# A change to a kernel

A Trainium2 kernel in raw Bass. Each change is traced through the code before it is run; then its result is given, and at the end why.

## The inputs

From the reference program:

~~~python
D_MODEL = 1024
BATCH = 1
SEQ = 512
DEPTH = 1
HEAD_DIM = 64
ATTN_HEADS = 8
ATTN_W = ATTN_HEADS * HEAD_DIM
CONV_W = 256
MEM_HEADS = 4
MEM_W = MEM_HEADS * HEAD_DIM
MIX_W = ATTN_W + CONV_W + MEM_W
N_MEM = 256
DILATED_PATTERNS = ((128, 1), (512, 4), (2048, 16))
ROPE_THETA = 500000.0
ROT_DIM = HEAD_DIM // 4
CONV_K = 31
FFN_CONV_K = 3
D_FF = 2816
IN_COLS = 3 * ATTN_W + 2 * CONV_W + MEM_W
SPLITS = (ATTN_W, 2 * ATTN_W, 3 * ATTN_W, 3 * ATTN_W + 2 * CONV_W)
NORM_EPS = 1e-6
NEG_INF = -1e30
DEPTH_2 = 2
FOX_HEADS = 8
NSA_HEADS = 8
NSA_KV_HEADS = 2
NSA_GROUP = NSA_HEADS // NSA_KV_HEADS
CMP_BLOCK = 32
CMP_STRIDE = 16
CMP_HIDDEN = 4 * HEAD_DIM
SEL_BLOCK = 64
SEL_TOPK = 16
WINDOW = 512
Q_BLOCK = 128
ROPE_DIM = HEAD_DIM // 4
D_FF_2 = 4 * D_MODEL
RMS_EPS = 1e-6
FORGET_BIAS_INIT = 3.0
FORCE_SCORE = 1e6
NEG_BIG = -1e30
FOX_W = FOX_HEADS * HEAD_DIM
NSA_W = NSA_HEADS * HEAD_DIM
KV_W = NSA_KV_HEADS * HEAD_DIM
D_IN = sum(SPLITS_2)
def setup_inputs(seed=0):
    out = dict(first_inputs(seed))
    for name, value in second_inputs(seed + 1).items():
        if name != "x":
            out[name + "_2"] = value
    return out
def setup_inputs(seed=0):
    import zlib
    import numpy as np
    out = dict(_drawn_inputs(seed))
    spreads = {}
    factors = {'mix_norm_g': 6.98,
     'mem_norm_g': 8.0,
     'q_norm_g': 8.0,
     'k_norm_g': 8.0,
     'mq_norm_g': 8.0,
     'mk_norm_g': 8.0,
     'conv_dw_b': 4.167,
     'conv_ln_g': 6.126,
     'conv_ln_b': 7.287,
     'ffn_norm_g': 3.717,
     'ffn_dw_b': 3.722,
     'norm_mix_2': 7.44,
     'b_forget_2': 5.378,
     'cmp_pos_2': 8.0,
     'cmp_b1_2': 8.0,
     'cmp_b2_2': 8.0,
     'norm_mlp_2': 3.831,
     'norm_final_2': 2.867}
    for name, (base, spread) in spreads.items():
        noise = np.random.default_rng([zlib.crc32(name.encode()), seed]).standard_normal(out[name].shape)
        drawn = base * np.exp(spread * noise) if base else spread * noise
        out[name] = __import__('jax').numpy.asarray(drawn.astype(out[name].dtype))
    for name, factor in factors.items():
        out[name] = (out[name] * factor).astype(out[name].dtype)
    return out
~~~

## The kernel

This version passes the check below. Parts that the changes do not touch are left out, as marked.

~~~python
import numpy as np
import concourse.bass as bass
from concourse import mybir
from contextlib import ExitStack
P = 128
S = 512
D = 1024
DC = D // P
HD = 64
NMEM = 256
CONV_K, CONV_W = 31, 256
HALO = CONV_K // 2
FF1, FF2 = 2816, 4096
LAYERS = 2
CMP_LEN, CMP_STEP = 32, 16
NCMP = (S - CMP_LEN) // CMP_STEP + 1
EPS = 1e-6
BIG = 1e30
TT = S // P
RING = 3
SINES_AT = 7
B_IN1, B_OUT1, B_UP1, B_DOWN1 = 0, 22, 30, 74
DOWN1_BLOCKS = 3
B_L = B_DOWN1 + DC * DOWN1_BLOCKS
# ... lines 25 to 28 left out
IN2, TURNS, GATES, BOTH, OUT2, UPDOWN = 0, 7, 31, 47, 55, 63
LAYER_BLOCKS = UPDOWN + 64
# ... lines 31 to 38 left out
PAR, _at = {}, 0
for _n, _w in _PAR:
    PAR[_n] = (_at, _w)
    _at += _w
NPAR = _at
WAKE = 18
EARLY = PAR["ffn_g"][0]
def build(nc, xT, memT, positions, wstream, params, fconst, bconst, lncount, trig2, out):
# ... lines 47 to 50 left out
    with ctx:
        KIB = 1024
        base = 16512
        def at(name, shape, dtype, offset):
            return nc.alloc_sbuf_tensor_at(name, [P, *shape], dtype, offset=base + offset)
        def sem(name):
# ... lines 57 to 62 stand in the diff
        hn_lo = at("hn_lo", [DC, S], f32r, 68 * KIB)
        R = 84 * KIB
        T = R + 88 * KIB
        q1 = at("q1", [4, S], f32, R)
        k1 = at("k1", [4, S], f32, R + 8 * KIB)
        v1 = at("v1", [TT, 512], f32, R + 24 * KIB)
# ... lines 69 to 108 left out
        fgs = at("fgs", [S], f32, R + 53 * KIB + 128)
# ... lines 110 to 120 left out
        cs2 = at("cs2", [2, S], f32, R + 82 * KIB)
# ... lines 122 to 138 left out
        prow = at("prow", [4, S], f32, T)
        pT = at("pT", [4, S], f32, T + 8 * KIB)
        pT2 = at("pT2", [4, S], f32, R + 16 * KIB)
        yrow = at("yrow", [4, S], f32, T)
        yout = at("yout", [DC, S], f32, 52 * KIB)
# ... lines 144 to 151 stand in the diff
        zero = at("zero", [1], f32, Q + 32 + 1024 + 512)
        cols = at("cols", [4, 64], f32, Q + 32)
        cmpc = at("cmpc", [4, TT, 8], f32, Q + 32 + 1024)
        rs = at("rs", [S], f32, Q + 64 + 1024 + 512)
        csc = at("csc", [2, 32], f32, Q + 64 + 1024 + 512 + 2048)
        assert base + Q + 64 + 1024 + 512 + 2048 + 256 <= nc.sbuf_usable_end
# ... lines 158 to 163 stand in the diff
        headsel = bc[:, 5 * P + 4 * 248:].rearrange("p (h n) -> p h n", h=8)
        def pcol(name, i=0, n=1):
            a = PAR[name][0] + i
            return par[:, a:a + n]
        ps = [ctx.enter_context(nc.psum_tensor(f"bank{i}", [P, S], f32)) for i in range(8)]
        w_loaded = [sem(f"w_loaded{i}") for i in range(RING)]
        wake_set, zero_set, w_rounded, w_split, blocks_done = sem("wake_set"), sem("zero_set"), sem("w_rounded"), sem("w_split"), sem("blocks_done")
        x_loaded = [sem(f"x_loaded{n}") for n in range(4)]
        mem_loaded, par_loaded, mask_loaded, pos_loaded, lnc_loaded = (
            sem(n) for n in ("mem_loaded", "par_loaded", "mask_loaded", "pos_loaded", "lnc_loaded"))
        norm_sq, norm_sum, norm_rt, norm_hi, norm_lo = (
            sem(n) for n in ("norm_sq", "norm_sum", "norm_rt", "norm_hi", "norm_lo"))
        par_early, fc_loaded, norm_cols = sem("par_early"), sem("fc_loaded"), sem("norm_cols")
        norm_acc, norm_ri, norm_row = sem("norm_acc"), sem("norm_ri"), sem("norm_row")
        csc_kept, trig_scaled = sem("csc_kept"), sem("trig_scaled")
        rope_split, rot_rounded = sem("rope_split"), sem("rot_rounded")
        rs_kept, rs_applied, rope_in, gated = sem("rs_kept"), sem("rs_applied"), sem("rope_in"), sem("gated")
        act_took, dve_took, dve_chain, act_chain = (
            sem(n) for n in ("act_took", "dve_took", "dve_chain", "act_chain"))
# ... lines 183 to 189 left out
        scored, row_min, row_exp, row_sum, p_scaled, p_turned, p_kept, pv_done = (
            sem(n) for n in ("scored", "row_min", "row_exp", "row_sum", "p_scaled", "p_turned", "p_kept",
# ... lines 192 to 194 left out
        ln_ri, ln_row = sem("ln_ri"), sem("ln_row")
# ... lines 196 to 199 left out
        fg_turned, fg_abs, fg_exp, fg_log, fg_cum, fg_parts = (
            sem(n) for n in ("fg_turned", "fg_abs", "fg_exp", "fg_log", "fg_cum", "fg_parts"))
# ... lines 202 to 208 left out
        trig2_loaded, out_full, out_stored = sem("trig2_loaded"), sem("out_full"), sem("out_stored")
        tiles, taken = [], {"act": 0, "dve": 0, "w1": 0}
# ... lines 211 to 214 left out
        def tile(kind, i, block, n, bank=None):
# ... lines 216 to 234 left out
        LIN = []
# ... lines 236 to 256 left out
        def took(t):
            return {"act": act_took, "dve": dve_took, "w1": w1_took}[tiles[t][5]], tiles[t][6]
# ... lines 259 to 268 left out
        NORM_AFTER = {2: OUT1, 3: DN1, 4: LIN[0]["out"], 5: LIN[0]["down1"], 6: LIN[1]["out"], 7: LIN[1]["down1"]}
# ... lines 270 to 272 left out
        NORM_G = {0: "mix_g", 1: "mem_g", 2: "ffn_g", 3: "norm_mix0", 4: "norm_mlp0", 5: "norm_mix1",
# ... lines 274 to 277 left out
        UN = [(k, p + 4 * r, t) for p in range(4) for both in ((0, 3), (1, 2)) for k in ("sel", "win")
              for t in both for r in range(2)]
        units, FIRST = list(U1), {"b1": 0}
# ... lines 281 to 286 left out
        def width(u):
            kind, _, t = units[u][:3]
            return S if kind == "b1" else NMEM if kind == "mem" else P * (t + 1)
# ... lines 290 to 309 left out
        def group_output(u):
            _, h, t = units[u][:3]
            t2 = units[u + 2][2]
            both, row = ((ya_hi, ya_lo), h // 2) if units[u][0] == "fox" else ((yn_hi, yn_lo), h % 4)
            return [y[:, row, :].rearrange("p (t n) -> p t n", n=P)[:, t:t2 + 1:t2 - t, :] for y in both]
        def turned(u):
            return pT2 if units[u][0] == "fox" and (u - FIRST["fox", units[u][3]]) // 4 % 2 else pT
        def values_read(j):
            if units[j][0] == "sel":
                return pv_sel, sum(1 for v in range(0, j + 1, 4) if units[v][0] == "sel")
            return pv_done, outputs_before(j) + 1
        def outputs_before(u):
            pairs = sum(1 for v in range(0, u, 2) if units[v][0] in ("b1", "mem"))
# ... lines 323 to 328 stand in the diff
            sp.dma_start(w_raw[:, 0, :], wstream[0]).then_inc(w_loaded[0], 16)
            for n in range(4):
                sp.dma_start(x[:, 2 * n:2 * n + 2, :], xT[:, 2 * n:2 * n + 2, :]).then_inc(x_loaded[n], 16)
            for s in range(1, RING):
                sp.dma_start(w_raw[:, s, :], wstream[s]).then_inc(w_loaded[s], 16)
            sp.dma_start(mem_x[:, :, :], memT).then_inc(mem_loaded, 16)
            def load(slot, b, unsplit_before=False):
                if unsplit_before:
                    sp.wait_ge(blocks_done, b + (1 - RING))
                else:
                    sp.wait_ge(w_split, b + (1 - RING))
                sp.dma_start(w_raw[:, slot, :], wstream[b]).then_inc(w_loaded[slot], 16)
# ... lines 341 to 348 left out
            for n, (b0, b1) in enumerate(RUNS):
                b0 = max(b0, SINES_AT)
# ... lines 351 to 368 left out
        def _(pool):
            def split(slot, loads, b, first=False):
                pool.wait_ge(w_loaded[slot], loads * 16)
                if not first:
                    pool.wait_ge(blocks_done, b + (1 - RING))
                nc.gpsimd.tensor_tensor(w_hi[:, slot, :], w_raw[:, slot, :], zeros,
                                        ALU.add).then_inc(w_rounded, 1)
                pool.wait_ge(w_rounded, b + 1)
                nc.gpsimd.tensor_tensor(w_lo[:, slot, :], w_raw[:, slot, :], w_hi[:, slot, :].bitcast(f32),
                                        ALU.subtract).then_inc(w_split, 1)
# ... lines 379 to 381 left out
            zeros = bass.AP(zero[:, :].tensor, zero[:, :].offset, [zero[:, :].ap[0], [0, 1024]])
            pool.wait_ge(zero_set, 1)
            for s in range(RING):
                split(s, 1, s, first=True)
            def split_run(b0, b1):
                with pool.Fori(0, (b1 - b0) // RING) as turn:
                    for j in range(RING):
# ... lines 389 to 396 stand in the diff
                            slot, loads = (b1 + j) % RING, turn * 2 + ((b1 + j) // RING + 1)
                            if j in (0, 3):
                                pool.wait_ge(w_loaded[slot], loads * 16)
                                pool.wait_ge(w_split, turn * 6 + (b1 + j))
                                pool.sem_inc(w_rounded, 1)
                                pool.sem_inc(w_split, 1)
                            else:
                                split(slot, loads, turn * 6 + (b1 + j))
        @block.tensor
        def _(pe):
            last_on_bank = {}
            def linear(t, hi, lo, cols_, chunks, ready=None, first_chunk=0, last=True, base=0, part=None):
                kind, i, block_, n, bank, _, _ = tiles[t]
                c0, c1 = part or (0, chunks)
                if c0 == 0:
                    if bank in last_on_bank:
                        pe.wait_ge(*took(last_on_bank[bank]))
                    last_on_bank[bank] = t
                for c in range(c0, c1):
                    b_, j = block_ + (c + base) // 8, (c + base) % 8
                    if j == 0 or c == 0:
                        pe.wait_ge(w_split, b_ + 1)
                    if ready is not None:
                        pe.wait_ge(ready[0], ready[1] + c + 1)
                    wh, wl = w_hi[:, b_ % RING, j * P:(j + 1) * P], w_lo[:, b_ % RING, j * P:(j + 1) * P]
                    a_h, a_l = hi[:, first_chunk + c, 0:cols_], lo[:, first_chunk + c, 0:cols_]
                    nc.tensor.matmul(ps[bank][:, 0:cols_], wh, a_h, start=c == 0, stop=False)
                    nc.tensor.matmul(ps[bank][:, 0:cols_], wh, a_l, start=False, stop=False)
                    mm = nc.tensor.matmul(ps[bank][:, 0:cols_], wl, a_h, start=False, stop=c == chunks - 1)
                    if last and (j == 7 or c == chunks - 1):
                        mm.then_inc(blocks_done, 1)
            def linear_end(t, hi, lo, half, c0, c1):
                _, _, block_, _, bank, _, _ = tiles[t]
                if half == c0 == 0:
                    pe.wait_ge(*took(last_on_bank[bank]))
                cs_, sums = end_half(half), ps[(bank, 0)[half]]
                for c in range(c0, c1):
                    b_, j = block_ + c // 8, c % 8
                    if half == 0 and j == 0:
                        pe.wait_ge(w_split, b_ + 1)
# ... lines 437 to 454 left out
            def end_spread(half):
                pe.wait_ge(end_ri, half + 1)
                for t in (2 * half, 2 * half + 1):
                    col = ri[:, t:t + 1]
                    mm = nc.tensor.matmul(ps[5 + half][:, t * P:(t + 1) * P],
# ... lines 460 to 465 stand in the diff
                pe.wait_ge(w_split, b_ + 1)
                for c in range(4 * q, 4 * q + 4):
                    rows, j = slice(64 * (c % 2), 64 * (c % 2) + 64), c % 4
                    mm = nc.tensor.matmul(ps[bank][rows, kv * 256:(kv + 1) * 256], cmp_g[:, kv, c, :],
                                          w_raw[:, b_ % RING, j * 256:(j + 1) * 256], start=c < 2, stop=c >= 14)
                mm.then_inc(blocks_done, 1)
# ... lines 472 to 478 left out
            def norm_rows(n):
                pe.wait_ge(norm_acc, adds_before(n + 1))
                if n == 2:
                    pe.wait_ge(qk_final, len(QK))
                else:
                    pe.wait_ge(norm_rt, n)
                nc.tensor.matmul(ps[7][:, :], mean1024, acc[:, :], start=True, stop=True).then_inc(norm_sum, 1)
            def norm_mean_half(n, part, cols_=S):
# ... lines 487 to 495 left out
                src = (sq if n != 1 else sqm)[:, last, :] if part else (acc if n != 1 else accm)[:, :]
# ... lines 497 to 513 left out
            def linear_pair(ta, tb, ready, n=None):
                for c in range(DC):
                    linear(ta, hn_hi, hn_lo, S, DC, ready, part=(c, c + 1))
                    linear(tb, hn_hi, hn_lo, S, DC, part=(c, c + 1))
                    if n is not None and c == 3:
                        norm_rows(n)
            def turn_tile(src, bank, n, rows=P):
                for t in range(n):
                    mm = nc.tensor.transpose(ps[bank][:, t * rows:(t + 1) * rows], src[0:rows, t * P:(t + 1) * P],
                                             ident[0:rows, 0:rows])
                return mm
# ... lines 525 to 534 left out
            def scores(i, u0, freed, n=2):
                kind = units[i][0]
                for u in range(i, i + n):
                    _, h, t = units[u][:3]
                    w = width(u)
                    if u - u0 < 4:
                        pe.wait_ge(*freed[u - u0])
                    elif in_place(u - 4):
                        pe.wait_ge(p_scaled, u - 3)
                    else:
                        pe.wait_ge(row_min if units[u - 4][0] == "b1" else row_exp, u - 3)
                    if kind == "fox":
                        nc.tensor.matmul(s_bank(u)[:, 0:w], headsel[0:96, h, :], c3[0:96, 0:w], start=True, stop=False)
                for u in range(i, i + n):
                    _, h, t = units[u][:3]
                    w = width(u)
                    r = slice(HD * (u % 2), HD * (u % 2) + HD)
                    if kind == "b1":
                        q_, k_ = q1[r, h // 2, t * P:(t + 1) * P], k1[r, h // 2, :]
                    elif kind == "mem":
                        q_, k_ = qm[r, h // 2, t * P:(t + 1) * P], km[r, h // 2, :]
                    elif kind == "fox":
                        q_, k_ = qa[r, h // 2, t * P:(t + 1) * P], ka[r, h // 2, 0:w]
                    else:
                        q_ = qb[r, h % 4, t * P:(t + 1) * P]
                        k_ = ksw[r, 0 if kind == "sel" else 1, 0:w]
                    mm = nc.tensor.matmul(s_bank(u)[:, 0:w], q_, k_, start=kind != "fox", stop=True)
                    mm.then_inc(scored, 1)
            def turn(j, u0):
                for u in (j, j + 1):
                    pe.wait_ge(p_scaled, u + 1)
                    if u - 2 >= u0:
                        pe.wait_ge(p_kept, u - 1)
# ... lines 568 to 570 left out
                    mm.then_inc(p_turned, 1)
            def values(j):
                kind, _, t = units[j][:3]
                n = width(j) // P
                pe.wait_ge(p_kept, j + 2)
# ... lines 576 to 578 left out
                for c in range(n):
                    for u in (j, j + 1):
                        h = units[u][1]
                        rows = slice(HD * (u - j), HD * (u - j) + HD)
# ... lines 583 to 589 left out
            def group_values(j):
                kind, h, t = units[j][:3]
                t2 = units[j + 2][2]
                pe.wait_ge(p_kept, j + 4)
# ... lines 594 to 596 left out
                for c in range(t2 + 1):
                    for r in range(2):
                        first = h * HD if kind == "fox" else 0
                        v_ = keys[:, c, first + r * HD:first + (r + 1) * HD]
                        rows = slice(HD * r, HD * r + HD)
# ... lines 602 to 609 left out
                        mm = nc.tensor.matmul(ps[6][HD * r:HD * r + HD, 0:2 * P], vbd[:, r, (h % 4) * HD:(h % 4 + 1) * HD],
                                              cprobT[:, t:t2 + 1:t2 - t, r * P:(r + 1) * P], start=False, stop=True)
                mm.then_inc(pv_sel if kind == "sel" else pv_done, 1)
            def attend_first(u1, freed):
                for j in range(0, u1 + 4, 4):
# ... lines 615 to 623 stand in the diff
                        values(j - 2)
                    if j < u1:
                        turn(j, 0)
                    for n in range(j, j + 4):
                        between1(n)
            def attend(u0, un, freed, gate_tiles, mix):
# ... lines 630 to 653 left out
                pe.wait_ge(c_kept, TT * (LIN_OF[u0] + 1))
# ... lines 655 to 687 left out
            def between1(i):
                if i == 4:
                    pe.wait_ge(ln_ri, 1)
                    for t in range(TT):
                        col = lni[:, t:t + 1]
                        mm = nc.tensor.matmul(ps[3][:, t * P:(t + 1) * P],
                                              bass.AP(col.tensor, col.offset, [col.ap[0], [0, P]]), ident,
                                              start=True, stop=True)
                    mm.then_inc(ln_row, 1)
            def compressed_scores(u0, t):
# ... lines 698 to 703 left out
                for pair in range(4):
                    both = ps[3][:, 0:8 * NCMP].rearrange("p (g s n) -> p g s n", g=2, s=4)[:, :, pair, :]
# ... lines 706 to 717 left out
            for i in range(len(IN1) + 2):
# ... lines 719 to 746 left out
                if 0 <= i - 1 < len(IN1):
# ... lines 748 to 760 left out
                    if t in TURNED:
# ... lines 762 to 766 left out
                        turn_tile(vt1[:, TURNED[t] % 2, :], 6, w // P).then_inc(v_turned, 1)
                if 0 <= i - 2 < len(IN1) and IN1[i - 2] in QK:
# ... lines 769 to 775 left out
                    turn_tile(tmp[:, 2, :], 7, tokens(t) // P).then_inc(qk_row, 1)
# ... lines 777 to 791 left out
            for l in range(LAYERS):
# ... lines 793 to 797 left out
                def finish(m):
# ... lines 799 to 806 left out
                    if kind == "v":
                        pe.wait_ge(*took(t))
                        pe.wait_ge(v_kept, v_done)
                        turn_tile(sq[:, v_done % 2, :], 6, TT).then_inc(v_turned, 1)
                        v_done += 1
                for i in range(len(jobs) + 2):
                    if i == 0:
                        pe.wait_ge(mask_loaded, 16)
                    if i < len(jobs) and tiles[jobs[i]][0] == "w1":
                        if tiles[jobs[i]][1] == 0:
                            pe.wait_ge(norm_rt, 4 + 2 * l)
                        if tiles[jobs[i]][1] % 2 == 0:
# ... lines 819 to 825 stand in the diff
                        pe.wait_ge(*took(jobs[i - 3]))
                        pe.wait_ge(fg_parts, l + 1)
                        scores(FIRST["fox", l], FIRST["fox", l], first_free)
                        linear(jobs[i], hn_hi, hn_lo, S, DC, part=(4, DC))
                    elif i < len(jobs) - 1 and i > 2 and tiles[jobs[i - 1]][0] == "w1":
                        linear(jobs[i], hn_hi, hn_lo, S, DC, part=(0, 4))
                        finish(i - 2)
                        linear(jobs[i], hn_hi, hn_lo, S, DC, part=(4, DC))
                    elif i in (15, 25):
# ... lines 835 to 838 left out
                        linear(jobs[i], hn_hi, hn_lo, S, DC, part=(4, DC))
                    elif 1 < i < len(jobs):
                        linear(jobs[i], hn_hi, hn_lo, S, DC)
                        if tiles[jobs[i - 2]][0] == "w1":
                            linear_w1(jobs[i - 2], 1)
                    if 0 <= i - 1 < len(jobs) and not (i < len(jobs) and tiles[jobs[i]][0] == "w1"):
# ... lines 845 to 851 stand in the diff
                            mm = nc.tensor.matmul(ps[4][0:8, t * P:S], lf[:, t, :], tri[:, 0:S - t * P],
                                                  start=t == 0, stop=t == TT - 1)
                        mm.then_inc(fg_cum, 1)
                    if i == 15:
                        pe.wait_ge(*took(ph["cmp"][1]))
                        for g in range(2):
                            for f in range(2):
                                mm = nc.tensor.matmul(ps[4][:, g * NCMP:(g + 1) * NCMP], pcol(f"w2_k{l}", f * P, P),
# ... lines 860 to 866 left out
                    if i == 25:
                        pe.wait_ge(*took(ph["cmp"][3]))
# ... lines 869 to 876 left out
                u0, u1 = FIRST["fox", l], FIRST["nsa", l] + len(UN)
                attend(u0, FIRST["nsa", l], first_free, ph["gates"], [pair[0] for pair in ph["mix"]])
                for m in range(DC):
# ... lines 880 to 882 left out
                    if m == 0:
                        pe.wait_ge(o_lo, outputs_before(u1))
# ... lines 885 to 915 left out
        def _(act):
# ... lines 917 to 940 left out
            def norm(n, src):
                for c in range(DC):
# ... lines 943 to 947 left out
                    A(sq[:, c % 2, :], src[:, c, :], ACT.Square).then_inc(norm_sq, 1)
                act.wait_ge(norm_sum, n + 1)
                A(rt[:, 0:TT], ps[7][:, 0:TT], ACT.Sqrt, bias=pcol("eps")).then_inc(norm_rt, 1)
            def norm_end():
                for c in range(DC - 1):
                    act.wait_ge(dve_took, tiles[NORM_AFTER[7][c]][6])
# ... lines 954 to 960 left out
                for half in range(2):
# ... lines 962 to 965 left out
                    A(rt[:, ts_], end_bank(half)[:, ts_], ACT.Sqrt, bias=pcol("eps")).then_inc(end_rt, 1)
            def norm_ahead(n, ts_):
                for c in range(DC):
                    act.wait_ge(dve_took, tiles[ts_[c]][6])
                    A(hn_hi[:, c, :], x[:, c, :], ACT.Identity, scale=pcol(NORM_G[n], c)).then_inc(norm_hi, 1)
# ... lines 971 to 976 left out
                A(rt[:, :], ps[7][:, :], ACT.Sqrt, bias=pcol("eps")).then_inc(norm_rt, 1)
            def exp_row(u):
                kind, w = units[u][0], width(u)
                act.wait_ge(row_min, u + 1)
                src = srow[:, u % 4, :] if kind == "b1" else s_bank(u)[:, 0:w]
# ... lines 982 to 985 left out
                else:
                    ins.then_inc(row_sum, 1)
                    act.wait_ge(row_sum, sum(1 for v in units[:u + 1] if v[0] in GATED))
                    _, h, t = units[u][:3]
                    a_ = 3 * h + (1 if kind == "sel" else 2)
                    A(cols[:, 3, k:k + 1], cols[:, 1, k:k + 1], ACT.Copy, scale=gates[:, t, a_:a_ + 1]).then_inc(row_exp, 1)
            def keep_turned(u):
                act.wait_ge(p_turned, u + 1)
                A(turned(u)[:, u % 4, 0:width(u)], ps[4 + u % 2][:, 0:width(u)], ACT.Copy).then_inc(p_kept, 1)
            def attend_first(u1):
                for j in range(0, u1 + 4, 4):
                    if 0 < j < u1:
# ... lines 998 to 1004 stand in the diff
                        exp_row(j + 2)
                        exp_row(j + 3)
                        keep_turned(j)
                        keep_turned(j + 1)
            def attend(u0, un, gate_tiles):
                for g in range(9):
                    j = u0 + 4 * g
                    if g:
                        keep_turned(j - 4)
                        keep_turned(j - 3)
# ... lines 1015 to 1027 left out
                for g in range(1, 17):
# ... lines 1029 to 1033 left out
                    act.wait_ge(*took(gate_tiles[g - 1]))
# ... lines 1035 to 1049 left out
            def compressed_keep(u0, t):
                act.wait_ge(c_turned, TT * LIN_OF[u0] + t + 1)
# ... lines 1052 to 1054 left out
            act.dma_start(par[:, EARLY:], params[:, EARLY:]).then_inc(par_loaded, 16)
# ... lines 1056 to 1063 left out
            for i in range(len(IN1) + 1):
# ... lines 1065 to 1080 left out
                if i < len(IN1):
                    t = IN1[i]
                    kind, idx, _, _, bank = tiles[t][:5]
# ... lines 1084 to 1142 left out
            for c in range(2):
                act.wait_ge(ln_full, c + 1)
                A(lny[:, c, :], lny[:, c, :], ACT.Silu, bias=pcol("ln_b", c)).then_inc(act_chain, 1)
# ... lines 1146 to 1148 left out
            for j in range(22 + 1):
                for k in range(2):
                    if j < 22:
# ... lines 1152 to 1156 left out
                        A(yrow[:, (2 * j + k) % 4, :], ps[tiles[t][4]][:, :], ACT.Identity, scale=pcol("ffn_w", 3 * ch + 1),
                          bias=pcol("ffn_b", ch)).then_inc(ff_lin, 1)
                    p_ = j - 1
                    if p_ >= 0 and k == 0:
                        act.wait_ge(*took(UP1[2 * p_]))
# ... lines 1162 to 1166 left out
            for l in range(LAYERS):
                ph = LIN[l]
                norm_ahead(3 + 2 * l, LIN[0]["down1"] if l else DN1)
                act.dma_start(cs2[:, :, :], trig2).then_inc(trig2_loaded, 16)
                jobs = ph["in"]
                for i in range(len(jobs) + 1):
                    if i < len(jobs):
                        t = jobs[i]
                        kind, idx, _, _, bank = tiles[t][:5]
                        if kind in ("qr", "kr"):
                            act.wait_ge(blocks_done, filled(t))
                        elif kind not in ("cp", "w1"):
                            act.wait_ge(rs_applied, SCALED[t])
                        src = ps[bank]
                        if kind == "kz":
                            A(ka[:, idx, :], src[:, :], ACT.Copy).then_inc(act_took, 1)
                        elif kind == "v":
                            vi = v_done + V_SEQ[idx]
# ... lines 1185 to 1191 stand in the diff
                            A(rope_hi[:, rn % 2, :], src[:, :], ACT.Copy,
                              scale=-0.125 if kind == "qr" else 1.0).then_inc(rope_in, 1)
                        elif kind == "cmp":
                            if idx:
                                act.wait_ge(cmp_full, 2 * l + 1)
                            for g in range(2):
                                A(cmp_t[0:64, g, :], src[64 * g:64 * g + 64, :], ACT.Copy)
                                ins = A(cmp_t[64:128, g, 0:S - 1], src[64 * g:64 * g + 64, 1:S], ACT.Copy)
                            ins.then_inc(act_took, 1)
# ... lines 1201 to 1208 left out
                    if i >= 2 and tiles[jobs[i - 2]][0] == "w1" and tiles[jobs[i - 2]][1] % 2:
                        t = jobs[i - 2]
                        kv = tiles[t][1] // 2
                        act.wait_ge(blocks_done, filled(t))
                        A(w1sum[:, :], ps[7][:, kv * 256:(kv + 1) * 256], ACT.Copy).then_inc(w1_kept, 1)
                        act.wait_ge(w1_folded, 2 * l + kv + 1)
                        for f in range(2):
                            a_ = P + (2 * kv + f) * 2 * NCMP
                            A(hidc[:, kv, f, :], ps[4][:, a_:a_ + 2 * NCMP], ACT.Gelu_apprx_tanh,
                              bias=pcol(f"b1_{'kv'[kv]}{l}", f)).then_inc(w1_took, 1)
# ... lines 1219 to 1228 left out
                for half in range(2):
                    for i, t in enumerate(ph[f"up{half}"]):
                        n = 22 + 32 * l + 16 * half + i
                        act.wait_ge(*took(t))
                        act.wait_ge(ff_lo, n - 1)
                        if half and i == 0:
                            act.wait_ge(blocks_done, filled(ph["down0"][-1]))
# ... lines 1236 to 1244 left out
        def _(dve):
# ... lines 1246 to 1265 left out
            def scale(t):
                dve.wait_ge(blocks_done, filled(t))
                bank = ps[tiles[t][4]]
                V.tensor_tensor(bank[:, :], bank[:, :], rs[:, :], ALU.mult).then_inc(rs_applied, 1)
# ... lines 1270 to 1284 left out
            def norm_low(n, src, hi, lo, chunks):
                for c in chunks:
                    dve.wait_ge(norm_hi, DC * n + c + 1)
                    V.scalar_tensor_tensor(out=lo[:, c, :], in0=src[:, c, :], scalar=pcol(NORM_G[n], c),
                                           in1=hi[:, c, :].bitcast(f32), op0=ALU.mult, op1=ALU.subtract).then_inc(norm_lo, 1)
# ... lines 1290 to 1295 left out
            def conv_tap():
# ... lines 1297 to 1301 left out
                src, w = conv_in[:, c, k:k + S], pcol("conv_w", c * CONV_K + k)
                run = ps[3][:, :]
                if k == 0:
                    dve.wait_ge(*took(IN1[2 * c]))
                    dve.wait_ge(par_loaded, 16)
                    if c:
                        dve.wait_ge(conv_taps, n)
                    ins = V.tensor_scalar(run, src, w, pcol("conv_b", c), ALU.mult, ALU.add)
                else:
                    dve.wait_ge(conv_taps, n)
                    ins = V.scalar_tensor_tensor(out=conv_acc[:, c, :] if k == CONV_K - 1 else run, in0=src,
# ... lines 1313 to 1321 stand in the diff
                dve.wait_ge(c_scored, TT * LIN_OF[u0] + t + 1)
                sc = ps[3][:, 0:8 * NCMP].rearrange("p (h n) -> p h n", h=8)
                mn = cmpc[:, 0, t, :]
                link(V.tensor_reduce(mn, sc, AX.X, ALU.min))
                mnb = bass.AP(mn.tensor, mn.offset, [mn.ap[0], [1, 8], [0, NCMP]])
                V.tensor_tensor(crow[:, 0:8 * NCMP].rearrange("p (h n) -> p h n", h=8), sc, mnb,
                                ALU.subtract).then_inc(c_shift, 1)
            def compressed_scale(u0, t):
                dve.wait_ge(c_exp, TT * LIN_OF[u0] + t + 1)
# ... lines 1331 to 1337 left out
                w_ = cmpc[:, 3, t, :]
# ... lines 1339 to 1368 left out
            def write_output(j, hi, lo, n):
                dve.wait_ge(pv_done, outputs_before(j) + 1)
                src = ps[6][:, P * right_pair(j):P * right_pair(j) + P] if units[j][0] in ("b1", "mem") else ps[6][:, 0:n]
                if len(hi.shape) == 3:
                    src = src.rearrange("p (h n) -> p h n", n=P)
                V.tensor_copy(hi, src).then_inc(o_hi, 1)
                dve.wait_ge(o_hi, outputs_before(j) + 1)
                V.tensor_tensor(lo, src, hi.bitcast(f32), ALU.subtract).then_inc(o_lo, 1)
            def attend_first(u1):
                for j in range(0, u1 + 4, 4):
                    if j < u1:
# ... lines 1380 to 1395 stand in the diff
                    if g:
                        minima(j)
                    minima(j + 2)
                    if g:
                        scale_rows(j)
# ... lines 1401 to 1407 left out
                for g in range(1, 17):
# ... lines 1409 to 1413 left out
                    dve.wait_ge(blocks_done, filled(gate_tiles[g - 1]))
# ... lines 1415 to 1424 left out
            def add_residual(ts_, n=None):
                for m, t in enumerate(ts_[:-1] if n == 7 else ts_):
                    dve.wait_ge(blocks_done, filled(t))
# ... lines 1428 to 1430 left out
                    if n is not None and n < 7:
                        dve.wait_ge(norm_hi, DC * n + m + 1)
                        V.scalar_tensor_tensor(out=hn_lo[:, m, :], in0=x[:, m, :], scalar=pcol(NORM_G[n], m),
                                               in1=hn_hi[:, m, :].bitcast(f32), op0=ALU.mult,
                                               op1=ALU.subtract).then_inc(norm_lo, 1)
# ... lines 1436 to 1439 left out
            for c in range(DC):
# ... lines 1441 to 1443 left out
                if c >= 2:
                    dve.wait_ge(norm_lo, c - 1)
# ... lines 1446 to 1480 left out
            for i in range(len(IN1) + 2):
# ... lines 1482 to 1507 left out
                if 0 <= i - 1 < len(IN1) and IN1[i - 1] in QK:
                    t = IN1[i - 1]
                    kind, idx, _, _, bank = tiles[t][:5]
                    if t in ROPE:
                        n = ROPE[t]
                        part = (t1, ri)[n % 2]
# ... lines 1514 to 1538 left out
                if 0 <= i - 2 < len(IN1) and IN1[i - 2] in QK:
# ... lines 1540 to 1543 left out
                    if t in ROPE:
                        n = ROPE[t]
                        part = (t1, ri)[n % 2]
                        dve.wait_ge(rope_sum, n + 1)
                        if kind == "q":
                            V.tensor_tensor(q1[:, idx, :], ps[7][:, :], part[:, :], ALU.mult).then_inc(qk_final, 1)
                        else:
                            V.tensor_tensor(k1[:, idx, :], ps[7][:, :], part[:, :], ALU.mult).then_inc(qk_final, 1)
# ... lines 1552 to 1567 left out
            for j in range(22 + 1):
                for k in range(2):
# ... lines 1570 to 1572 left out
                    if p_ >= 0 and k == 0:
                        dve.wait_ge(*took(UP1[2 * p_ + 1]))
# ... lines 1575 to 1582 left out
                    if j < 22:
                        t = UP1[2 * j + k]
                        ch, y, src = j + 22 * k, yrow[:, (2 * j + k) % 4, :], ps[tiles[t][4]]
# ... lines 1586 to 1592 left out
            for l in range(LAYERS):
                ph = LIN[l]
                dve.wait_ge(blocks_done, B_L + l * LAYER_BLOCKS)
                V.memset(kc[:, :, :], 0.0)
                V.memset(vbd[:, :, :], 0.0)
                V.memset(cmp_g[:, :, :, 2 * NCMP:], 0.0)
                V.tensor_copy(rot_r[:, :], rot).then_inc(rot_rounded, 1)
# ... lines 1600 to 1608 stand in the diff
                        t = jobs[i - 2]
                        kind, idx, _, _, bank = tiles[t][:5]
                        dve.wait_ge(fg_parts, l + 1)
                        dve.wait_ge(trig_scaled, 2 * (l + 1))
                        dve.wait_ge(roped, roped_n - len(ROPE))
                        dve.wait_ge(rotated, roped_n + 1)
                        V.scalar_tensor_tensor(out=t1[:, :], in0=ps[bank][:, :], scalar=-0.125 if kind == "qr" else 1.0,
                                               in1=cs2[:, 0, :], op0=ALU.mult, op1=ALU.mult).then_inc(dve_took, 1)
                        link(V.tensor_tensor(ps[5][:, :], ps[5][:, :], cs2[:, 1, :], ALU.mult))
                        dve.wait_ge(*took(t))
# ... lines 1619 to 1623 left out
                    if i < len(jobs) and tiles[jobs[i]][0] in ("qr", "kr"):
                        kind, idx, _, _, bank = tiles[jobs[i]][:5]
# ... lines 1626 to 1633 left out
                    if i == 26:
                        dve.wait_ge(cmp_out, 2 * l + 2)
                        a_ = PAR[f"b2_v{l}"][0]
                        for r in range(4):
                            ins = V.tensor_tensor(vbd[32 * r:32 * r + NCMP, :, r * HD:(r + 1) * HD],
                                                  ps[6][0:NCMP, 0:P].rearrange("p (g d) -> p g d", g=2),
                                                  par[0:NCMP, a_:a_ + P].rearrange("p (g d) -> p g d", g=2), ALU.add)
                        ins.then_inc(cmp_kept, 1)
                        minima(FIRST["fox", l])
                        scale_rows(FIRST["fox", l])
                    if i < len(jobs) and tiles[jobs[i]][0] == "cp":
# ... lines 1645 to 1650 stand in the diff
                            V.tensor_tensor(cs2[:, n, :], cs2[:, n, :], rs[:, :], ALU.mult).then_inc(trig_scaled, 1)
                    if i < len(jobs) and tiles[jobs[i]][0] == "cmp":
                        kv = tiles[jobs[i]][1]
                        dve.wait_ge(*took(jobs[i]))
                        for g in range(2):
                            src = cmp_t[:, g, 0:1]
                            src = bass.AP(src.tensor, src.offset, [src.ap[0], [2, 16], [CMP_STEP, NCMP]])
                            d = cmp_g[:, kv, :, g * NCMP:(g + 1) * NCMP]
# ... lines 1659 to 1662 left out
                    if i == 3:
                        dve.wait_ge(fg_turned, l + 1)
                        z, za, ze = z32[:, 0, :, :], z32[:, 1, :, :], z32[:, 2, :, :]
                        w_, s_, s2, p_, mz = (s8[:, n, :, :] for n in range(5))
# ... lines 1667 to 1694 left out
                    if i == 17:
                        dve.wait_ge(roped, roped_n - len(ROPE))
                        dve.wait_ge(cmp_out, 2 * l + 1)
                        V.tensor_scalar(t1[:, 0:62], ps[4][:, 0:62], pcol(f"b2_k{l}"), None, ALU.add).then_inc(cmp_biased, 1)
                    if i == 19:
                        dve.wait_ge(cmp_rot, l + 1)
                        for g in range(2):
# ... lines 1702 to 1705 left out
                            rows = slice(64 * g, 64 * g + 64)
# ... lines 1707 to 1758 left out
    at = {"ga": (glu, 0, 256), "gg": (glu, 128, 256), "q": (w, 0, P), "k": (w, 512, P), "v": (w, 1024, P),
          "qm": (w, 2048, P), "km": (kvm, 0, P), "vm": (kvm, 256, P)}
# ... lines 1761 to 1783 left out
        out.append(np.stack([_blocks(ga), _blocks(gb)], axis=1).reshape(-1, P, 1024))
# ... lines 1785 to 1789 left out
    return np.ascontiguousarray(np.concatenate(out, axis=0))
def _params(i):
    f = np.float32
    par = np.zeros((P, NPAR), f)
    def put(name, a):
        at, w = PAR[name]
# ... lines 1796 to 1832 left out
def _constants():
# ... lines 1834 to 1839 left out
            rot[h + d, h + d + 8] = 1.0
    headmean = (p[:, None] // HD == p[None, :] // HD).astype(f) / HD
    tri = (np.arange(S)[None, :] >= p[:, None]).astype(f)
    end = np.arange(NCMP) * CMP_STEP + CMP_LEN - 1
    valid0 = np.zeros((P, 32), f)
# ... lines 1845 to 1852 stand in the diff
    cmask = np.broadcast_to(cmask, (P, TT, 8, NCMP)).reshape(P, -1)
    sel = np.zeros((P, 8, P), f)
    for h in range(8):
        for part in (0, 32, 64):
            sel[part + h, h, :] = 1.0
    bconst = np.concatenate([np.eye(P, dtype=f), causal, cmask, sel.reshape(P, -1)], axis=1).astype(np.dtype("bfloat16"))
    i = np.arange(S)
# ... lines 1860 to 1887 left out
~~~

## The check

Each version is built for the chip and then run in the instruction-level simulator with its race detector on. The run must end, and the outputs must be finite and agree with the reference within bounds. A version can fail by a data race, a semaphore race, a deadlock, NaN or inf, wrong values, a read of memory that it has not written, or a refusal by the build. The simulator fills memory that was never written with NaN and refuses most reads of bytes that still belong to an earlier tile. The race detector takes semaphore waits and drains, with what follows from them, as order. Queue order serves between TensorE's matmuls and transposes, except in the row-tile case below; on another engine it does not order a compute instruction's write after an earlier compute instruction's read, whatever the distance. It also counts as data races, when nothing orders them, two engines on one PSUM bank and 32-partition quadrant, reads included; two matmuls from different row tiles of one tiling mode into one bank and quadrant; and two Pool instructions in which different Q7 cores both read or both write the same 16 partitions, the cores being counted from each operand's start partition. A wait on an engine's compute instruction covers its earlier compute instructions. Most reads of SBUF or PSUM bytes last written under another tensor's name are refused, padding included.

## Change 1, to the kernel above

~~~diff
--- before.py
+++ after.py
@@ -57,6 +57,7 @@
             return ctx.enter_context(nc.semaphore(name))
         w_raw = at("w_raw", [RING, 1024], f32, 0)
         w_hi = at("w_hi", [RING, 1024], f32r, 12 * KIB)
+        w_gate = at("w_gate", [RING, 1024], f32, 12 * KIB)
         w_lo = at("w_lo", [RING, 1024], f32r, 24 * KIB)
         x = at("x", [DC, S], f32, 36 * KIB)
         hn_hi = at("hn_hi", [DC, S], f32r, 52 * KIB)
@@ -144,8 +145,8 @@
         Q = T + 16 * KIB
         par = at("par", [NPAR], f32, Q)
         Q += (NPAR * 4 + 31) // 32 * 32
-        fc = at("fc", [5 * P + S + 96], f32, Q)
-        Q += (5 * P + S + 96) * 4
+        fc = at("fc", [5 * P + S + 128], f32, Q)
+        Q += (5 * P + S + 128) * 4
         bc = at("bc", [5 * P + 4 * 248 + 8 * P], bf16, Q)
         Q += (5 * P + 4 * 248 + 8 * P) * 2
         neg_g = at("neg_g", [2], f32, Q)
@@ -158,6 +159,7 @@
         ident, rot, headmean, mean1024, mean256 = (fc[:, i * P:(i + 1) * P] for i in range(5))
         tri = fc[:, 5 * P:5 * P + S]
         valid0 = fc[:, 5 * P + S:5 * P + S + NCMP]
+        fold_gate = fc[:, 5 * P + S + 96:5 * P + S + 128]
         fold = fc[:, 5 * P + S + 32:5 * P + S + 32 + 2 * NCMP]
         identb, causal = bc[:, 0:P], bc[:, P:5 * P]
         cmask = bc[:, 5 * P:5 * P + 4 * 248].rearrange("p (t n) -> p t n", t=4)
@@ -323,6 +325,9 @@
             return pairs + sum(1 for v in range(0, u, 4) if units[v][0] in ("fox", "win"))
         RUNS = [(RING, B_L + TURNS), (B_L + TURNS + 24, B_L + LAYER_BLOCKS + TURNS),
                 (B_L + LAYER_BLOCKS + TURNS + 24, NBLOCKS)]
+        GATE_BLOCK = [B_L + l * LAYER_BLOCKS + IN2 for l in range(LAYERS)]
+        def gate_weights(slot):
+            return w_gate[:, slot, 0:DC * 32]
         block = ctx.enter_context(nc.Block())
         @block.sync
         def _(sp):
@@ -389,8 +394,24 @@
                         split((b0 + j) % RING, turn + ((b0 + j) // RING + 1), turn * RING + (b0 + j))
                 for b in range(b0 + (b1 - b0) // RING * RING, b1):
                     split(b % RING, b // RING + 1, b)
+            def scale_gate(l):
+                b = GATE_BLOCK[l]
+                slot = b % RING
+                pool.wait_ge(w_loaded[slot], 16 * (b // RING + 1))
+                pool.wait_ge(blocks_done, b + (1 - RING))
+                pool.wait_ge(par_loaded, 16)
+                pool.sem_inc(w_rounded, 1)
+                w_ = w_raw[:, slot, :].rearrange("p (c n) -> p c n", n=P)[:, :, 0:32]
+                g_ = pcol(NORM_G[3 + 2 * l], 0, DC)
+                nc.gpsimd.tensor_tensor(gate_weights(slot).rearrange("p (c n) -> p c n", n=32), w_, bass.AP(g_.tensor, g_.offset, [g_.ap[0], [1, DC], [0, 32]]),
+                                        ALU.mult).then_inc(w_split, 1)
             for n, (b0, b1) in enumerate(RUNS):
-                split_run(b0, b1)
+                if n < LAYERS:
+                    split_run(b0, GATE_BLOCK[n])
+                    scale_gate(n)
+                    split_run(GATE_BLOCK[n] + 1, b1)
+                else:
+                    split_run(b0, b1)
                 if b1 < NBLOCKS:
                     with pool.Fori(0, 4) as turn:
                         for j in range(6):
@@ -460,6 +481,22 @@
                                           bass.AP(col.tensor, col.offset, [col.ap[0], [0, P]]),
                                           ident, start=True, stop=True)
                 mm.then_inc(end_row, 1)
+            def linear_gate(t, n):
+                _, _, block_, _, bank, _, _ = tiles[t]
+                pe.wait_ge(*took(last_on_bank[bank]))
+                last_on_bank[bank] = t
+                pe.wait_ge(w_split, block_ + 1)
+                for c in range(DC):
+                    pe.wait_ge(*took(NORM_AFTER[n][c]))
+                    rows = slice(32 * (c % 4), 32 * (c % 4) + 32)
+                    mm = nc.tensor.matmul(ps[bank][rows, :], gate_weights(block_ % RING)[:, 32 * c:32 * c + 32], x[:, c, :],
+                                          start=c < 4, stop=c >= 4)
+                mm.then_inc(blocks_done, 1)
+            def turn_gate():
+                for t in range(TT):
+                    mm = nc.tensor.matmul(ps[4][:, t * 32:(t + 1) * 32], fgs[:, t * P:(t + 1) * P], fold_gate,
+                                          start=True, stop=True)
+                mm.then_inc(fg_turned, 1)
             def linear_w1(t, half):
                 _, n, block_, _, bank, _, _ = tiles[t]
                 kv, b_, q = n // 2, block_ + 3 * half, 2 * (n % 2) + half
@@ -615,9 +652,11 @@
                     if j < u1:
                         if units[j] == ("mem", 0, 0):
                             pe.wait_ge(qk_final, len(QK))
-                        if j:
+                        if j > 4:
                             scores(j, 0, freed)
                         scores(j + 2, 0, freed)
+                        if j == 0:
+                            scores(4, 0, freed)
                     if j:
                         turn(j - 2, 0)
                         values(j - 4)
@@ -819,7 +858,11 @@
                             pe.wait_ge(cmp_full, 2 * l + tiles[jobs[i]][1] // 2 + 1)
                         linear_w1(jobs[i], 0)
                     elif i == 0:
-                        linear_pair(jobs[0], jobs[1], (norm_lo, DC * (3 + 2 * l)), 3 + 2 * l)
+                        for c in range(DC):
+                            linear(jobs[1], hn_hi, hn_lo, S, DC, (norm_lo, DC * (3 + 2 * l)), part=(c, c + 1))
+                            if c == 5:
+                                linear_gate(jobs[0], 3 + 2 * l)
+                                norm_rows(3 + 2 * l)
                     elif i == len(jobs) - 1:
                         linear(jobs[i], hn_hi, hn_lo, S, DC, part=(0, 4))
                         pe.wait_ge(*took(ph["in"][1]))
@@ -845,7 +888,7 @@
                         finish(i - 1)
                     if i == 2:
                         pe.wait_ge(*took(jobs[0]))
-                        turn_tile(fgs[:, :], 4, TT, 32).then_inc(fg_turned, 1)
+                        turn_gate()
                     if i == 7:
                         pe.wait_ge(fg_log, l + 1)
                         for t in range(TT):
@@ -998,7 +1041,8 @@
                         exp_row(j)
                     if j:
                         keep_turned(j - 2)
-                        keep_turned(j - 1)
+                        if units[j - 1][0] == "b1":
+                            keep_turned(j - 1)
                     if 0 < j < u1:
                         exp_row(j + 1)
                     if j < u1:
@@ -1185,7 +1229,7 @@
                             act.wait_ge(v_turned, vi - 1)
                             A(sq[:, vi % 2, :], src[:, :], ACT.Copy).then_inc(act_took, 1)
                         elif kind == "gate":
-                            A(fgs[0:32, :], src[0:32, :], ACT.Identity, bias=par[0:32, PAR[f"fgate_b{l}"][0]:PAR[f"fgate_b{l}"][0] + 1]).then_inc(act_took, 1)
+                            A(fgs[:, :], src[:, :], ACT.Identity, bias=pcol(f"fgate_b{l}")).then_inc(act_took, 1)
                         elif kind in ("qr", "kr"):
                             rn = roped_n + idx + (4 if kind == "kr" else 0)
                             act.wait_ge(roped, max(rn - 1 - len(ROPE), 0))
@@ -1313,9 +1357,10 @@
                                                  scalar=w, in1=run, op0=ALU.mult, op1=ALU.add)
                 ins.then_inc(conv_taps, 1)
             def between1(i):
-                if i == 6:
-                    dve.wait_ge(ln_row, 1)
-                    for c in range(2):
+                if i in (4, 8):
+                    if i == 4:
+                        dve.wait_ge(ln_row, 1)
+                    for c in (i // 4 - 1,):
                         V.scalar_tensor_tensor(out=lny[:, c, :], in0=conv_acc[:, c, :], scalar=pcol("ln_g", c),
                                                in1=ps[3][:, :], op0=ALU.mult, op1=ALU.mult).then_inc(ln_full, 1)
             def compressed_shift(u0, t):
@@ -1380,16 +1425,20 @@
                         if j:
                             minima(j)
                         minima(j + 2)
+                    if j and units[j - 1][0] == "mem":
+                        dve.wait_ge(p_turned, j)
+                        V.tensor_copy(turned(j - 1)[:, (j - 1) % 4, 0:width(j - 1)],
+                                      ps[5][:, 0:width(j - 1)]).then_inc(p_kept, 1)
+                    if j < u1:
                         for u in (j, j + 1):
                             scale_row(u)
-                    for n in range(j, j + 4):
-                        between1(n)
                     if j:
                         dve.wait_ge(pv_done, outputs_before(j))
                         write_output(j - 4, *output(j - 4), P)
                         write_output(j - 2, *output(j - 2), P)
                     if j < u1:
                         scale_rows(j + 2)
+                    between1(j)
             def attend(u0, un, gate_tiles):
                 for g in range(9):
                     j = u0 + 4 * g
@@ -1600,9 +1649,6 @@
                 link(V.memset(c3[:, :], 0.0))
                 norm_factor(3 + 2 * l)
                 jobs = ph["in"]
-                dve.wait_ge(trig2_loaded, 16 * (l + 1))
-                V.tensor_copy(csc[:, :, 0:NCMP],
-                              cs2[:, :, CMP_LEN - 1:CMP_LEN - 1 + CMP_STEP * (NCMP - 1) + 1:CMP_STEP]).then_inc(csc_kept, 1)
                 dve.wait_ge(rs_kept, 3 + 2 * l)
                 for i in range(len(jobs) + 2):
                     if 0 <= i - 2 < len(jobs) and tiles[jobs[i - 2]][0] in ("qr", "kr"):
@@ -1645,6 +1691,10 @@
                         dve.wait_ge(blocks_done, filled(jobs[i]))
                         V.scalar_tensor_tensor(out=qa[:, tiles[jobs[i]][1], :], in0=ps[tiles[jobs[i]][4]][:, :], scalar=-0.125,
                                                in1=rs[:, :], op0=ALU.mult, op1=ALU.mult).then_inc(dve_took, 1)
+                    if i == 5:
+                        dve.wait_ge(trig2_loaded, 16 * (l + 1))
+                        V.tensor_copy(csc[:, :, 0:NCMP],
+                                      cs2[:, :, CMP_LEN - 1:CMP_LEN - 1 + CMP_STEP * (NCMP - 1) + 1:CMP_STEP]).then_inc(csc_kept, 1)
                     if i == 6:
                         dve.wait_ge(csc_kept, l + 1)
                         for n in range(2):
@@ -1845,8 +1895,9 @@
     valid0[:, :NCMP] = end[None, :] <= p[:, None]
     n = np.arange(64)
     both = ((p[:, None] % 64 == n[None, :]) & (n[None, :] < 2 * NCMP)).astype(f)
+    parts = (p[:, None] % 32 == np.arange(32)[None, :]).astype(f)
     fconst = np.concatenate([np.eye(P, dtype=f), rot, headmean, np.full((P, P), 1 / D, f),
-                             np.full((P, P), 1 / CONV_W, f), tri, valid0, both], axis=1)
+                             np.full((P, P), 1 / CONV_W, f), tri, valid0, both, parts], axis=1)
     causal = np.concatenate([np.zeros((P, 3 * P), f), np.where(p[None, :] > p[:, None], f(BIG), f(0))], axis=1)
     q = np.arange(S).reshape(TT, P).T
     cmask = np.where(end[None, None, None, :] <= q[:, :, None, None], f(0), f(BIG))
~~~

### Trace

1. Hunks in diff order.
- `w_gate` [3,1024] f32 shares 12 KiB with `w_hi`.
- `fc` grows by 32 columns, and `fold_gate` is columns 96..127 past `tri`.
- `GATE_BLOCK`, `gate_weights`: first 256 elements of a slot.
- Pool: `scale_gate`, with runs cut around the gate block; `w_rounded`, `w_split`.
- PE: `linear_gate` (32-row strips of the gate's bank) and `turn_gate` (`ps[4]`).
- PE `attend_first`: `scores(4)` issued at j=0.
- PE i==0: `linear_pair` replaced. i==2: `turn_gate`.
- ACT: the keep of a mem unit j-1 dropped. ACT gate: `fgs` on 128 partitions.
- DVE: LayerNorm products at j=4 and j=8; the keep of unit j-1 from `ps[5]`; `between1(j)` last.
- DVE: `csc` copy moved to i==5.
- Host: `parts` appended to `fconst`.

2. Block arithmetic. B_L = 74+24 = 98, LAYER_BLOCKS = 127. RUNS[0] = (3,105), gate 98: `split_run(3,98)` has 31 turns (3..95) and then 96, 97. Gate slot 98%3 = 2, loads 33; blocks 2,5,..,98 are 33 loads. `split_run(99,105)` is two turns. RUNS[1] = (129,232), gate 225: 32 turns exactly, slot 0, loads 76; then 226..231 start on slot 1 with loads 76, 76, 77. No block is skipped or taken twice.

3. Does `pool.sem_inc(w_rounded, 1)` race? The previous split ended with `pool.wait_ge(w_rounded, b + 1)`, so every earlier increment has landed. The value becomes 99 after block 98, and split(99) then waits for 100, which only its own addition supplies. `w_split` comes from the multiply itself, behind the earlier subtract on Pool. Closed.

4. `w_gate` over `w_hi`. Block 95 was last in slot 2; `pool.wait_ge(blocks_done, b + (1 - RING))` is ≥96, so PE finished block 95, and PE itself had waited for its `w_split`, which covers Pool's read of `w_hi`. Next, block 101 writes all of `w_hi[:, 2, :]` after blocks_done ≥99, the increment of `linear_gate`. PE reads 256 elements under the name `w_gate`, exactly those Pool wrote; block 101 is read as `w_hi` only after a full rewrite. SP reloads `w_raw` slot 2 after w_split ≥99, so after the multiply's read. The operands start at partition 0, so Q7 cores keep their own partitions. Gains are read after `par_loaded`; that `norm_mix0` lies past EARLY is in the omitted table.

5. `linear_gate`. jobs[1] (block 99) runs c=0..5, the gate follows, then c=6,7. blocks_done becomes 99 at the gate and 100 at c=7, the old order. Are four strips in one bank legal? Each product has K=128, hence one row tile, and writes partitions 32(c%4). c=0..3 start, c=4..7 add in the same strip. The Trainium skill's PSUM page says `first_mm` clears the bank only on the quadrants written, so strip 1's start leaves strip 0 intact. Output starts 0/32/64/96 are the column tiles that its TensorE page admits. Operands are both f32.

6. Is x final? `pe.wait_ge(*took(NORM_AFTER[n][c]))` is the `dve_took` after which ACT's `norm_ahead` also reads x. Does waiting for all eight at c=5 block? DVE's residual adds need down-projection blocks that PE has already issued and `norm_hi` from ACT; neither needs the gate. `norm_rows` moves from c=3 to c=5, and DVE's `rs` comes later; jobs[1] and the gate need no `rs` on PE. No cycle.

7. Gate after the products. `scale` multiplies all of `bank[:, :]`, and all four strips are written. ACT adds `pcol(f"fgate_b{l}")` over 128 rows: would the bias be added four times by the fold? `par` begins as zeros and the `put` for this column is omitted; if only the head rows are filled, the sum is right. No printed line shows otherwise. `turn_gate` gives out[token, n] = sum over p%32==n of fgs[p, token], at columns t*32, the layout the transposes gave. `fgs` is declared [P, S], so rows 32..127 are its own bytes; its neighbours in R are in omitted lines.

8. Constants: 640 + 512 + 32 + 64 + 32 = 1280 columns equal `5 * P + S + 128`. The growth is 128 bytes; NPAR is omitted, so the total cannot be formed.

9. PE order in `attend_first`. j=0: scores 2, scores 4, turn(0). Units 4 and 5 wait for row_min 1 and 2, or p_scaled 1 and 2 if in place. DVE gets there with only scored ≤4. j=4 skips `scores(4)` and does 6; j=8 does 8 and 10. `scored` stays in unit order. The waits on DVE results also follow DVE's earlier query and key writes.

10. Two engines now raise `p_kept`: can a wait be met by the wrong one? Take j=36 with units[35] mem. PE's turn(34) waits p_kept 33 for unit 34 and 34 for unit 35, before unit 35 is turned; DVE's increment for 35 needs p_turned ≥36, so it cannot fill those. Unit 31 was covered by values(30), which waited for 32. values(32) needs 34, already met. values(34) waits for 36, which needs both ACT's 34 and DVE's 35, since unit 36 is not yet turned. turn(36) asks 35 and 36 afterwards. Every threshold is reached by one set of increments. At j=u1, values(u1-2) again collects both before the fox units.

11. DVE's copy: `ps[5]`, slot 3 of `pT`. ACT reads `ps[4]`, a different bank. Slot 3's former reader, values(j-6), precedes turn(j-2) on PE; TensorE matmuls complete in program order, so p_turned ≥j covers it. The next write of bank 5 follows values(j-2).

12. Deadlock with the copy before `scale_row(j)`? turn(j-2) needs p_scaled j (`scale_rows(j-2)`, previous trip) and p_kept j-2 (ACT, previous trip). scores(j+2) before it needs rows through j-1, also previous trip. DVE reaches the copy after `minima(j+2)`, whose scores PE has issued. `exp_row(j+1)` follows ACT's keep of j-2, which needs only p_turned j-1. The chain moves.

13. `between1`: j=4 gives c=0 and waits for `ln_row`; PE posts it after turn(4), whose p_scaled 5 and 6 come from `scale_row(4)`, `scale_row(5)` earlier in that trip. j=8 gives c=1. ACT awaits `ln_full` 1 then 2 later, both supplied. Nothing printed writes `ps[3]` between the two trips.

14. `csc`: the copy at i==5 waits for the load; at i==6 `dve.wait_ge(csc_kept, l + 1)` still precedes the in-place scaling of `cs2`. The compressed rotation at i==19 is later.

15. The riskiest new access is the shared `p_kept` with DVE reading `ps[5]`; values(j-2) waiting for j closes it. Remaining doubt lies in the omitted bias rows, the space around `fc`, and neighbours of `fgs`. The forecast is that the version passes.

Verdict before the run: it passes the check (chance of passing: 79 in 100).

### Result

The version failed with a data race.

~~~text
RaceCondition: Single-core race (core 0)
WRITE(prow_127) without proper synchronization with prior op READ(prow_127) which is PE instruction #995, but this WRITE is only synchronized with PE instructions through #994.
Prior Instruction I-2081 :  PE Matmult wait:S[p_kept]>=34 out=[dt.float32@bank5_set:[[512, 128], [1, 128]]] in=[dt.float32@fc_133_set:[[1280, 128], [1, 128]], dt.float32@prow_127_set+1536:[[2048, 128], [1, 128]]] start_tensor_calc=True stop_tensor_calc=True is_transpose=True tile_size=(128, 128) tile_position=(0, 0) 
Current Instruction I-13034 : ACT Activation wait:S[row_min]>=40 out=[dt.float32@prow_127_set+1536:[[2048, 128], [1, 256]], dt.float32@cols_137_set+119:[[256, 128], [1, 1]]] in=[dt.float32@bank7_set:[[512, 128], [1, 256]], dt.float32@cols_137_set+55:[[256, 128], [1, 1]], -1, 0] func=ActivationFunctionType.Exp  update:S[row_exp]++1
~~~

## Trying a fix

The message sets ACT's Exp, waiting for `row_min` 40 and so unit 39, against the PE transpose that reads `prow` at +1536, slot 3, after `p_kept` 34: unit 35 in `turn(34)`. Unit 39 uses slot 3 again. ACT has waited only for `p_turned` 35, in `keep_turned(34)`, which likely covers PE #994, not #995. The change's `if units[j - 1][0] == "b1":` dropped `keep_turned(35)`, and with it ACT's wait for `p_turned` 36. DVE now waits for 36 in its copy, but only after `minima(38)` has raised `row_min` to 40. A repair can give ACT the wait for `p_turned` j before `exp_row(j + 3)`, without taking the copy back. An `else` beside the dropped keep serves every mem trip and also j == u1, before the fox rows reuse `prow`.

~~~diff
--- before.py
+++ after.py
@@ -1044,4 +1044,6 @@
                         if units[j - 1][0] == "b1":
                             keep_turned(j - 1)
+                        else:
+                            act.wait_ge(p_turned, j)
                     if 0 < j < u1:
                         exp_row(j + 1)
~~~

ACT now sees unit j-1's transposes finished before it writes slot 3 again. Slots 0 to 2 keep their own `keep_turned` waits. No count changes, and `turn(j - 2)` needs only rows and keeps of the previous trip, so no cycle arises: the old code waited for the same value there. The main risk is a second fault that the early stop hid, in the later gate path, the bias rows or the neighbours of `fgs`. Chance of passing: 83 in 100.

The patched version passed the check.

The pass confirms that ACT lacked the wait for `p_turned` j; it shows nothing of a chip, and no hunk was run alone. The patch cures the race. Set before `exp_row(j + 1)`, the wait also holds back that row and `exp_row(j + 2)`, whose slots need no such wait, so their overlap with the second transpose is given up. That the fox rows reuse `prow` rests on left-out lines. No other printed place needs mending.

## Why change 1 failed

The check's rule decides: a write on ACT after a read on PE needs a wait, its own or an inherited one, that covers the read. Before the change that order came with the wait inside ACT's keep, not with the copy itself. The Trainium skill's architecture page calls unsynchronised access a real hazard, so a chip could transpose overwritten rows; ACT's work in between gives only a timing margin (not run).

The trace in hindsight. No step listed the waits that left ACT with the removed `keep_turned(j - 1)`. Steps 10 to 12 treated it as a move of data: step 11 checked "slot 3 of `pT`" and bank 5, the destination and source of the copy, but not `prow`, which the transpose reads. Step 12 observed that `exp_row(j+1)` "follows ACT's keep of j-2, which needs only p_turned j-1", used this only against deadlock, and stopped there.

Reading `prow = at("prow", [4, S], f32, T)` beside that remark would have raised the question of what frees each of its four slots. Step 15 named `values(j-2)` waiting for j as the closing line, but that protects `pT` and bank 5 only. The block, load and column counts of steps 2, 3 and 8 hold.

To carry over. When an evacuation moves to another engine, list what its wait ordered on the old engine, including reuse of the source rows that the awaited transpose reads, and see that each later writer there is still ordered by some wait, its own or an inherited one; add one only where none is left.
